# A change to a kernel

A Trainium2 kernel in raw Bass. Each change is traced through the code before it is run; then its result is given, and at the end why.

## The inputs

From the reference program:

~~~python
D_MODEL = 1024
BATCH = 1
SEQ = 256
DEPTH = 2
CTX_LEN = 256
GRID_W = 64
N_MIXERS = 2
N_HEADS = 16
N_KV_HEADS = 4
HEAD_DIM = D_MODEL // N_HEADS
KV_GROUP = N_HEADS // N_KV_HEADS
ROPE_PAIRS_PER_AXIS = HEAD_DIM // 4
ROPE_THETA = 10000.0
Q_BLOCK = 128
CONV_WIDTH = 31
CONV_PAD = CONV_WIDTH // 2
D_FF = (((8 * D_MODEL + 2) // 3 + 255) // 256) * 256
N_CONV_LAYERS = (DEPTH + N_MIXERS - 1) // N_MIXERS
N_ATTN_LAYERS = DEPTH // N_MIXERS
N_MOD = 6
EPS = 1e-6
HEAD_DIM_2 = 64
ROPE_DIMS = HEAD_DIM_2 // 4
ROPE_THETA_2 = 500000.0
CONV_W = 3
CONV_WIDTH_2 = 512
DIFF_HEADS = 4
DIFF_V_DIM = 2 * HEAD_DIM_2
NSA_HEADS = 8
NSA_GROUPS = 2
NSA_HPG = NSA_HEADS // NSA_GROUPS
CMP_BLOCK = 32
CMP_STRIDE = 16
SEL_BLOCK = 64
SEL_TOPK = 16
N_LOCAL_SEL = 2
WINDOW = 512
PHI_HIDDEN = 128
BRANCH_WIDTH = 512
N_BRANCHES = 3
D_FF_2 = 2816
ALPHA = (2 * DEPTH) ** 0.25
BETA = (8 * DEPTH) ** -0.25
LN_EPS = 1e-5
NEG = -1e30
BIG = 1e30
D_IN = sum(COL_SIZES)
def setup_inputs(seed=0):
    out = dict(first_inputs(seed))
    for name, value in second_inputs(seed + 1).items():
        if name != "x":
            out[name + "_2"] = value
    return out
def setup_inputs(seed=0):
    import zlib
    import numpy as np
    out = dict(_drawn_inputs(seed))
    spreads = {}
    factors = {'conv_b_pw1': 8.0,
     'conv_b_dw': 7.356,
     'conv_ln_b': 8.0,
     'conv_b_pw2': 6.771,
     'attn_q_g': 8.0,
     'attn_k_g': 8.0,
     'diff_subln_2': 8.0,
     'nsa_cmp_pos_2': 7.119,
     'ffn_conv_b_2': 6.073}
    for name, (base, spread) in spreads.items():
        noise = np.random.default_rng([zlib.crc32(name.encode()), seed]).standard_normal(out[name].shape)
        drawn = base * np.exp(spread * noise) if base else spread * noise
        out[name] = __import__('jax').numpy.asarray(drawn.astype(out[name].dtype))
    for name, factor in factors.items():
        out[name] = (out[name] * factor).astype(out[name].dtype)
    return out
~~~

## The kernel

This version passes the check below. Parts that the changes do not touch are left out, as marked.

~~~python
import numpy as np
from contextlib import ExitStack
import concourse.bass as bass
from concourse import mybir
F32 = mybir.dt.float32
F32R = mybir.dt.float32r
ACT = mybir.ActivationFunctionType
ALU = mybir.AluOpType
AX = mybir.AxisListType.X
D = 1024
T = 256
FT = 22
# ... lines 13 to 102 left out
def stream_plan():
    out, at = [], 0
    for blk in stream_blocks():
        width = blk[6]
        assert at % PIECE + width <= PIECE
        out.append((at, blk))
        at += width
    assert at % PIECE == 0
    return out, at
def vec_plan():
    off, at = {}, 0
# ... lines 114 to 128 left out
    off, at = {}, 0
# ... lines 130 to 133 left out
class Events:
# ... lines 135 to 139 left out
    def sig(self, name, *points):
        if name not in self.sems:
            self.sems[name] = self.make(name)
        self.value[name] = self.value.get(name, 0) + 1
        for p in points:
            assert not self.final or self.point[p] == (name, self.value[name]), p
            assert self.final or p not in self.point, p
            self.point[p] = (name, self.value[name])
        return self.sems[name]
    def on(self, *point):
        if not self.final:
            return None, 0
        name, v = self.point[point]
        return self.sems[name], v
# ... lines 154 to 158 left out
    def wait_ge(self, s, v):
        if s is not None and v > self.got.get(id(s), 0):
            self.e.wait_ge(s, v)
            self.got[id(s)] = v
# ... lines 163 to 168 left out
class Slots:
    def __init__(self, ev):
        self.ev, self.bufs, self.turn, self.held, self.until, self.before = ev, {}, {}, {}, {}, {}
# ... lines 172 to 174 left out
    def take(self, stage, name, key, *until):
        if not self.ev.final:
# ... lines 177 to 179 left out
            assert key not in self.until, key
            self.held.setdefault((kind, ids[i % len(ids)]), []).append((stage, i, key))
# ... lines 182 to 186 left out
    def settle(self):
        for users in self.held.values():
# ... lines 189 to 191 left out
    def at(self, key):
        if key not in self.until:
            return next(iter(self.until.values()))[1]
        return self.until[key][1]
def build(nc, wstream, vecs_d, const_d, xin, out):
# ... lines 197 to 208 left out
    ctx = ExitStack()
    with ctx:
        def sb(name, shape, dt=F32):
            return ctx.enter_context(nc.sbuf_tensor(name, shape, dt))
        raw = sb("raw", [128, NRAW, PIECE])
        whi = sb("whi", [128, NPIECE, PIECE], F32R)
        wlo = sb("wlo", [128, NPIECE, PIECE], F32R)
        X = sb("X", [128, 2, 8, T])
        Hh = sb("Hh", [128, 4096], F32R)
        Hl = sb("Hl", [128, 4096], F32R)
        Y = sb("Y", [128, 4096])
        VEC = sb("VEC", [128, nvec])
        CON = sb("CON", [128, ncon])
        MOD = sb("MOD", [128, 2, 48, 2])
        MA = sb("MA", [128, 2, 4, 2, 8])
        SM = sb("SM", [128, 256])
        XM = sb("XM", [128, 128])
        csz = sb("csz", [128, 8, 32 + 2 * (MOST - 1)])
        tmpb = sb("tmpb", [128, NTMP, 512])
        rtb = sb("rtb", [128, 2, T])
        def overlay(*specs):
            held = [nc.sbuf_tensor(name, shape, dt) for name, shape, dt in specs]
            got = [h.__enter__() for h in held]
            for h in reversed(held):
                h.__exit__(None, None, None)
            return got
        U, DG = overlay(("U", [128, 8, 2, 286], F32), ("DG", [128, 4, CONV_PE, 32], F32))
        HID = [overlay((f"hid_h{l}", [128, 4096], F32R), (f"hid_l{l}", [128, 4096], F32R)) for l in range(2)]
        K1h, K1l, V1 = overlay(("K1h", [128, 4, 512], F32R), ("K1l", [128, 4, 512], F32R), ("V1", [128, 4, 4, 64], F32))
        MIX = [overlay((f"DQ{l}", [128, 4, T], F32), (f"DK{l}", [128, 4, T], F32), (f"DV{l}", [128, 2, 512], F32),
# ... lines 239 to 245 stand in the diff
        s_vec, s_con, s_rest, s_x, s_out = (ctx.enter_context(nc.semaphore(n)) for n in (
            "vec_landed", "con_landed", "rest_landed", "x_landed", "out_landed"))
        vec_in, con_in, rest_in, x_in = (s_vec, 16), (s_con, 16), (s_rest, 32), (s_x, 32)
        def landed(p):
            return s_raw[p % NRAW], 16 * (p // NRAW + 1)
        slots = Slots(ev)
        slots.place(0, "pm", "bank", [2, 3, 4, 1, 0], [banks[i][:, :] for i in (2, 3, 4, 1, 0)])
        slots.place(0, "pt", "bank", range(5, 7), [b[:, :] for b in banks[5:7]])
        slots.place(0, "pst", "bank", [7], [banks[7][:, :]])
        slots.place(0, "root", "root", range(3), [SM[:, 218 + 8 * i:226 + 8 * i] for i in range(3)])
        slots.place(0, "small", "small", range(8), [SM[:, 16 + 12 * i:28 + 12 * i] for i in range(8)])
        slots.place(-2, "pm", "bank", range(0, 5), [b[:, :] for b in banks[0:5]])
        slots.place(-2, "pt", "bank", range(5, 7), [b[:, :] for b in banks[5:7]])
        slots.place(-2, "pst", "bank", [7], [banks[7][:, :]])
        slots.place(-1, "pm", "bank", [0], [banks[0][:, :]])
        slots.place(-1, "mods", "bank", [1], [banks[1][:, :]])
        slots.place(-1, "norm", "bank", [2, 3], [b[:, :] for b in banks[2:4]])
        slots.place(-1, "conv", "bank", range(4, 8), [b[:, :] for b in banks[4:8]])
        slots.place(0, "dg", "dg", range(len(CHUNKS)), [DG[:, :, i0:i0 + n, :] for i0, n in CHUNKS])
        slots.place(0, "rt", "rt", range(2), [rtb[:, i, :] for i in range(2)])
        def scratch(stage, **rings):
            for name, ids in rings.items():
                slots.place(stage, name, "tmp", ids, [tmpb[:, i, :] for i in ids])
        scratch(1, row=[0], sq=[1, 2, 3], acc=[4], t=[5, 6, 7], s=[8, 9, 10])
        scratch(1.02, part=[4, 5, 6, 7])
        scratch(1.06, ct=[5, 6, 7])
        scratch(1.1, sq=[1, 2, 3, 0], acc=[4], accb=[5], accc=[6], xz=[7, 10], root=[8, 9])
        scratch(1.2, rt=[1, 2, 3, 10], mt=[4, 5, 6, 7])
        scratch(1.25, row=[0])
# ... lines 275 to 304 left out
        def Q1(j):
            return Hh[:, j * 512 + T:(j + 1) * 512], Hl[:, j * 512 + T:(j + 1) * 512]
# ... lines 307 to 316 left out
        def gate_at(m):
            return X[:, 1, m, :] if m < 8 else Y[:, m * T:(m + 1) * T]
# ... lines 319 to 322 left out
        def probs(h):
            return Y[:, 1024 * (h % 4):1024 * (h % 4 + 1)].rearrange("p (s q) -> p s q", s=4)
        def unrolled(l, key):
            o = 2048 + T * (key[0] == "vc")
            return Y[:, o:o + T] if key[0] in ("kc", "vc") else slots.at(("r", l, key))[:, 0:T]
# ... lines 328 to 332 left out
        PC = Y[0:15, 0:2048].rearrange("p (h q) -> p h q", h=8)
# ... lines 334 to 379 left out
        def tensor(e):
# ... lines 381 to 385 left out
            def block(kind):
# ... lines 387 to 389 left out
                assert got == kind, (got, kind, at)
                return p, o, last
            def bank(ring, key, *until):
                for u in slots.take(part[0], ring, key, *until):
                    w.wait_ge(*u)
                return slots.at(key)
            def warm(dst, n):
                w.wait_ge(*con_in)
                for _ in range(n):
                    e.matmul(dst[:, 0:256], con("ident"), CON[:, coff["ident"]:coff["ident"] + 256], start=True, stop=True)
            def lin_first(keys, kt, src, n, high, low, until=None, between=lambda k: None, idle=0, short=()):
                got = [bank("pm", ("lin",) + key, *(until(key) if until else [("ev",) + key])) for key in keys]
                warm(got[0], idle)
                for k in range(kt):
                    xh, xl = src(k)
                    held = []
                    for ti, key in enumerate(keys):
# ... lines 407 to 412 left out
                        held.append((p, last, hi, c))
# ... lines 414 to 421 left out
                    for ti, key in enumerate(keys):
                        p, last, hi, c = held[ti]
# ... lines 424 to 428 left out
            def lin(keys, kt, src, n, xon, until=None, between=lambda k: None, idle=0):
                got = [bank("pm", ("lin",) + key, *(until(key) if until else [("ev",) + key])) for key in keys]
# ... lines 431 to 454 left out
            def lin_tok(key, kind, n, tiles, src, xon, until, between=lambda k: None):
                got = [bank("pm", ("lin", key, s), *until(s)) for s in range(tiles)]
# ... lines 457 to 474 left out
            def mod_half(name, m, half):
                n = MODS[name][1]
                if m == half == 0:
                    w.wait_ge(*on("sil"))
                    bank("pst" if name[0] == "T" or name == "S1" else "pm", ("mod", name), ("row", name))
# ... lines 480 to 503 left out
            def mod_tr(ring="pm"):
# ... lines 505 to 550 left out
            def sums_y(S, R, k):
                if not k:
                    bank("pst", ("stat", S), ("fresh", R))
# ... lines 554 to 560 left out
            def acc_sums(S, n, until=None):
                bank("pst", ("stat", S), until or ("root", S))
# ... lines 563 to 567 left out
            def widen(S, n, *until, ring="pt", r=None, idle=0):
# ... lines 569 to 576 left out
            def spread(S, n, until, root=None):
                b = bank("pt", ("spread", S), *until)
# ... lines 579 to 610 left out
            def norm_sums(k, first, last):
                w.wait_ge(*on("fin", k))
                quarters("cz", Y[:, k * 512:(k + 1) * 512], 512, first, last, ("zsum", k))
# ... lines 614 to 617 left out
            quarters("cs", Y[:, 0:512], 512, True, False, ("zsum", "cs"))
            w.wait_ge(*on("cv", 1))
            quarters("cs", Y[:, 512:1024], 512, False, True, ("sums", "cs"))
# ... lines 621 to 666 left out
            mod_tr("pst")
# ... lines 668 to 673 left out
            def ffn(l, parts, n, S, Yk):
                src = H2 if n == 512 else H1
                j0 = 0
                for pi, cnt in enumerate(parts):
                    ups = [("up", l, j0 + j, s) for j in range(cnt) for s in range(2)]
                    lin_first(ups[:FIRST], 8, src, n, hh(S), hx(S), idle=5 if l == pi == 0 else 0, between=lambda k: bite(1) if pi == 0 and k in ((2,) if l else (2, 3, 4)) else None)
                    for u in ups[FIRST:]:
                        lin([u], 8, src, n, hx(S))
                        if pi == 0 and u is ups[FIRST]:
                            mod_tr("pst")
# ... lines 684 to 706 left out
            def head_spread(key, n):
                b = bank("pt", ("spread", key), ("scaled", key))
# ... lines 709 to 719 left out
            def q_sums(j):
                if j == 0:
                    bank("pst", ("stat", "q"), ("root", "q"))
# ... lines 723 to 727 left out
                i.then_inc(sig("pe_stat", ("sums", ("q", j)), *([("sums", "q")] if j == 7 else [])), 1)
            early = [("q", 0), ("q", 1)]
            lin_first([("k", 0), ("k", 1)] + early, 8, H2, 512, hh("n2"), hx("n2"), idle=4, short=early)
            q_lin(2)
            head_sums(("k", 0), 512, "pst")
            head_sums(("k", 1), 512, "pt")
            lin_tok("v", "w", 256, 4, H2, hx("n2"), lambda s: [("vh", s)], between=key_spreads)
            q_sums(0)
            q_sums(1)
            for j in range(3, 8):
                q_lin(j)
                q_sums(j - 1)
            q_sums(7)
            feed("T0", "T1")
            bite(2)
            def a_scores(n0):
                for n in (n0, n0 + 1):
                    bank("pm", ("as", n), ("aexp", n))
                h, qt = pair_item(n0)
                w.wait_ge(*on("q1l", h // 2))
                g = h // 4
                w.wait_ge(*on("k1l", g // 2))
                w.wait_ge(*on("k1s", g // 2))
                for t in range(3):
                    for n in (n0, n0 + 1):
                        rows = slice(64 * (n % 2), 64 * (n % 2) + 64)
                        q = Q1(h // 2)[t == 1][rows, qt * 128:(qt + 1) * 128]
                        k = (K1l if t == 2 else K1h)[rows, 2 * (g // 2) + (n % 2 != g % 2), :]
                        i = e.matmul(slots.at(("as", n)), q, k, start=t == 0, stop=t == 2)
# ... lines 757 to 763 stand in the diff
                    i = e.transpose(b[:, s * 128:(s + 1) * 128], p[:, s * 128:(s + 1) * 128], con("ident"))
                i.then_inc(sig("pe_att", ("at", n)), 1)
            def a_values(hp):
                b = bank("pm", ("ao", hp), ("otl", hp))
                w.wait_ge(*on("vh", 3))
                for n in range(4 * hp, 4 * hp + 4):
                    w.wait_ge(*on("pt", n))
                for s in range(4):
                    for i_ in range(2):
                        i = e.matmul(b[64 * i_:64 * i_ + 64, 0:T], V1[:, s, hp // 2, :], probs(2 * hp + i_)[:, s, :],
                                     start=s == 0, stop=s == 3)
                i.then_inc(sig("pe_att", ("ao", hp)), 1)
            for P in range(19):
                if P < 16:
                    a_scores(2 * P)
                if P in (0, 1, 2, 4, 6, 8, 10, 12, 14, 17):
                    bite(1)
                if P in (10, 18):
# ... lines 782 to 794 stand in the diff
            singles([("wo", m) for m in range(8)], FIRST, 8, Q1, T, lambda k: [("oth", k)], lambda k: [("otl", k)])
            feed("G")
            b = bank("pst", ("stat", "y2"), ("fresh", "r2"))
            def token_halves(tile, o, first, last, point):
                for c in range(2):
                    i = e.matmul(b[32 * c:32 * c + 32, o:o + 128], con("mean", 0, 32), tile[:, c * 128:(c + 1) * 128],
                                 start=first, stop=last)
                i.then_inc(sig("pe_stat", point), 1)
            w.wait_ge(*on("acc", "y2"))
            token_halves(slots.at(("acc", "y2"))[:, 0:T], 0, True, False, ("asum", "y2"))
            token_halves(slots.at(("acc", "y2"))[:, T:2 * T], 256, False, False, ("asum", "y2c"))
            w.wait_ge(*on("acc", "y2b"))
            token_halves(slots.at(("acc", "y2b")), 128, False, False, ("asum", "y2b"))
            bite(1)
            for k in (6, 7):
                w.wait_ge(*on("sq", "y2", k))
                t = slots.at(("sq", "y2", k))
                token_halves(t[:, 0:T], 0, False, False, ("ysum", k))
                token_halves(t[:, T:2 * T], 256, False, False, ("xsum", "y2", k))
                w.wait_ge(*on("sq", "y2b", k))
                token_halves(slots.at(("sq", "y2b", k)), 128, False, k == 7, ("sums", "y2c") if k == 7 else ("xsum", "y2b", k))
            def widen_halves(S, until, idle):
                b = bank("pt", ("spread", S), until)
                warm(b, idle)
                w.wait_ge(*on("rec", S))
                for c in range(2):
                    i = e.matmul(b[:, c * 128:(c + 1) * 128], con("quad", c, c + 1, 0, 64).broadcast_to((64, 128)),
                                 slots.at(("root", S))[0:64, 0:128], start=True, stop=True)
                i.then_inc(sig("pe_stat", ("spread", S)), 1)
            bite(1)
# ... lines 825 to 829 left out
            for l in range(2):
# ... lines 831 to 841 left out
                def early(i):
# ... lines 843 to 846 left out
                    elif what[0] == "hidden":
                        b = bank("pst", ("hidrow", l), ("hidcopy", l))
# ... lines 849 to 864 left out
                def hidden_sum():
                    b = bank("pst", ("hid", l), ("gelu", l))
# ... lines 867 to 872 left out
                def hidden_w2():
                    gl = slots.at(("gl", l))
                    b = bank("pt", ("cmp", l), ("cmpc", l))
# ... lines 876 to 881 left out
                def d_scores(n):
                    h, qt = n // 2, n % 2
                    nk = 128 * (qt + 1)
                    for m in range(2):
                        b = bank("pm", ("ds", l, n, m), ("dmask", l, n, m))
# ... lines 887 to 890 left out
                def d_turn(n):
                    h, qt = n // 2, n % 2
                    b = bank("pt", ("dt", l, n), ("dte", l, n))
# ... lines 894 to 898 left out
                def d_value(h):
                    b = bank("pm", ("do", l, h), ("doe", l, h))
# ... lines 901 to 906 left out
                def d_sums(h):
                    b = bank("pst", ("dst", l, h), ("dvar", l, h))
# ... lines 909 to 934 left out
                def c_scores(qt):
                    for half in range(2):
                        bank("pm", ("cs", l, qt, half), ("cadd", l, qt, half))
# ... lines 938 to 945 left out
                def c_turn(qt):
                    s3 = slots.at(("cp", l, qt))[:, 0:120].rearrange("p (h n) -> p h n", h=8)
                    w.wait_ge(*on("cn", l, qt))
                    for hh in range(2):
                        b = bank("pt", ("ct", l, qt, hh), ("pc", l, qt, hh))
# ... lines 951 to 953 left out
                def n_scores(n0):
                    w.wait_ge(*on("zr", l, ("nq", 3)))
                    w.wait_ge(*on("kds", l, 1))
                    for n in (n0, n0 + 1):
                        bank("pm", ("ns", l, n), ("nmask", l, n))
# ... lines 959 to 967 left out
                def n_turn(n):
                    h, qt = pair_item(n)
                    b = bank("pt", ("nt", l, n), ("nte", l, n))
# ... lines 971 to 977 left out
                def n_values(hp):
                    b = bank("pm", ("no", l, hp), ("ycl", l, hp))
                    w.wait_ge(*on("pc", l, 1, 1))
                    w.wait_ge(*on("cmpc", l))
                    w.wait_ge(*on("nte", l, 4 * hp + 3))
                    w.wait_ge(*on("vda", l, 1))
                    halves = [(2 * hp + i, b[64 * i:64 * i + 64, 0:T]) for i in range(2)]
# ... lines 985 to 992 left out
                    i_.then_inc(sig("pe_att", ("no", l, hp)), 1)
# ... lines 994 to 1023 left out
                def centered(F, keys, kt, src, xh, xo):
                    b = bank("pt", ("cq", l, F), ("cvar", l, F))
# ... lines 1026 to 1037 left out
                    s = bank("pst", ("mean4", l, F), ("less4", l, F))
# ... lines 1039 to 1048 left out
                    db = bank("pt", ("dmean", l, F), ("lessd", l, F, 7), ("lnd2", l, F))
# ... lines 1050 to 1068 left out
            assert at[False] + at[True] == len(blocks)
        def scalar(e):
# ... lines 1071 to 1073 left out
            def hi_to(key, ahead=None):
                for s in range(nxt[0], reach(key, ahead) + 1):
# ... lines 1076 to 1079 left out
                    e.activation(whi[:, s % NPIECE, :], raw[:, p % NRAW, :], ACT.Copy).then_inc(sig("act_hi", ("hi", p)), 1)
# ... lines 1081 to 1088 left out
            def row(stage, name):
                t = buf(stage, "row", ("row", name), ("modtr", name))
                w.wait_ge(*on("modmm", name))
                e.activation(t, slots.at(("mod", name)), ACT.Copy).then_inc(sig("act_mod", ("row", name)), 1)
# ... lines 1093 to 1110 left out
            def z_square(stage, S, k, slot):
# ... lines 1112 to 1117 left out
                for s in range(2):
                    i = e.activation(t[:, s * T:(s + 1) * T], Y[:, k * 512 + s * T:k * 512 + (s + 1) * T], ACT.Square,
# ... lines 1120 to 1149 left out
            e.activation(XM[:, :], slots.at(("stat", "x0"))[:, 0:128], ACT.Copy).then_inc(sig("act_root", ("xm",)), 1)
# ... lines 1151 to 1163 left out
            for j in range(8):
# ... lines 1165 to 1170 left out
                if 1 <= j <= len(CONV_DVE):
                    k = CONV_DVE[j - 1]
                    w.wait_ge(*on("u", k))
                    e.activation(two(Y[:, k * 512:(k + 1) * 512]), U[:, k, :, 0:T], ACT.Identity, bias=vec("conv_b_dw", k),
                                 scale=vec("conv_w_dw", k)).then_inc(sig("act_tap", ("tap", k, 0)), 1)
            def conv_square(k):
                t = buf(1, "sq", ("sq", "cv", k), ("xsum", "cv", k))
                w.wait_ge(*on("fin", k))
                e.activation(t, Y[:, k * 512:(k + 1) * 512], ACT.Square).then_inc(sig("act_sq", ("sq", "cv", k)), 1)
# ... lines 1180 to 1182 left out
            e.activation(t[:, 0:128], slots.at(("stat", "cs"))[:, 0:128], ACT.Copy, scale=4.0).then_inc(
# ... lines 1184 to 1186 left out
            e.activation(t, slots.at(("spread", "cs")), ACT.Copy, scale=-1.0).then_inc(sig("act_ev", ("shift",)), 1)
# ... lines 1188 to 1193 left out
            e.activation(Y[:, 7 * 512:8 * 512], slots.at(("conv", 3)), ACT.Identity, bias=vec("conv_b_dw", 7)).then_inc(
# ... lines 1195 to 1203 left out
            for k in range(8):
# ... lines 1205 to 1209 left out
                e.activation(H2(k)[0], t, ACT.Copy).then_inc(sig("act_x", ("xh", "cn", k)), 1)
                if k == 1:
                    row(1, "N")
            for m in range(8):
# ... lines 1214 to 1218 left out
                y = Y[:, m * 512:(m + 1) * 512]
# ... lines 1220 to 1230 left out
            def ffn(l, parts, n, Yk, stage):
                j0 = 0
                for pi, cnt in enumerate(parts):
                    def hidden(j):
# ... lines 1235 to 1237 left out
                        e.activation(hid(l, j - j0, n)[0], slots.at(("fs", l, j))[:, 0:n], ACT.Copy).then_inc(
# ... lines 1239 to 1256 left out
                    for m in range(8):
                        y = Y[:, m * 512:m * 512 + n]
                        hi_to(("down", l, pi, m))
                        if pi == 0:
                            w.wait_ge(*on("lin", "down", l, pi, m))
                            e.activation(y, slots.at(("lin", "down", l, pi, m))[:, 0:n], ACT.Copy).then_inc(
# ... lines 1263 to 1282 left out
            def head(key, n):
# ... lines 1284 to 1286 left out
                if key[0] == "k":
                    e.activation(t[:, 0:n], bk, ACT.Copy)
# ... lines 1289 to 1292 left out
            def q_hi(j):
                w.wait_ge(*on("roped", ("q", j)))
                w.wait_ge(*on("lin", "v", 3))
                e.activation(Q1(j)[0], slots.at(("hr", ("q", j)))[:, 0:T], ACT.Copy).then_inc(sig("act_q", ("q1h", j)), 1)
            for m in range(2):
                head(("k", m), 512)
            for j in range(2):
                head(("q", j), T)
            for m in range(2):
                root(("k", m), 8, ("wide", ("k", m)))
            head(("q", 2), T)
            hi_to(("k", 0), 6)
            for m in range(2):
                w.wait_ge(*on("roped", ("k", m)))
                e.activation(K1h[:, 2 * m, :], slots.at(("hr", ("k", m))), ACT.Copy).then_inc(sig("act_q", ("k1h", m)), 1)
            for s in range(4):
                b3 = slots.at(("lin", "v", s))[:, 0:256].rearrange("p (g d) -> p g d", g=4)
                w.wait_ge(*on("lin", "v", s))
                e.activation(V1[:, s, :, :], b3, ACT.Copy).then_inc(sig("act_v", ("vh", s)), 1)
            q_hi(0)
            for j in range(3, 8):
                hi_to(("q", j))
                head(("q", j), T)
                q_hi(j - 2)
            q_hi(6)
            w.wait_ge(*on("sums", "q"))
            e.activation(q_root, slots.at(("stat", "q"))[:, 0:32], ACT.Sqrt, bias=con("eps6")).then_inc(sig("act_root", ("root", "q")), 1)
            preload(ACT.Exp)
            def lam_exp(l):
                o = lam_at[l]
# ... lines 1323 to 1336 stand in the diff
                for n in (2 * P, 2 * P + 1) if P < 16 else ():
                    p = buf(3, "p", ("p", n), ("at", n))
                    sm = slots.at(("asm", n))
                    w.wait_ge(*on("negm", n))
                    e.activation(p, slots.at(("as", n)), ACT.Exp, bias=sm[:, 1:2], scale=q_scale(n), accum_out=sm[:, 2:3]).then_inc(
                        sig("act_att", ("aexp", n)), 1)
                if P == 1:
# ... lines 1344 to 1354 stand in the diff
                    row(3, "T0" if P == 8 else "T1")
                if P in (12, 14, 15, 16, 17):
                    hi_to(("q", 7), (12, 14, 15, 16, 17).index(P) + 1)
            preload(ACT.Sqrt)
            for m in range(8):
                y = Y[:, m * 512:m * 512 + T]
                hi_to(("wo", m))
                w.wait_ge(*on("lin", "wo", m))
                e.activation(y, slots.at(("lin", "wo", m))[:, 0:T], ACT.Copy).then_inc(sig("act_ev", ("ev", "wo", m)), 1)
                w.wait_ge(*on("ev", "wo", m))
                if m == 0:
                    w.wait_ge(*on("ma", 1, 1))
                    t = buf(3.5, "acc", ("acc", "y2"), ("asum", "y2c"))
                else:
                    t = buf(3.5, "sq", ("sq", "y2", m), ("accadd", "y2", m) if m < 6 else ("xsum", "y2", m))
                e.activation(t[:, 0:T], y, ACT.Square)
                e.activation(t[:, T:2 * T], y, ACT.Square, scale=MA[:, 1, 1, 0, m:m + 1]).then_inc(sig("act_sq", ("sq", "y2", m)), 1)
            root_y(3.5, "y2", "r2", 64)
            root_x(3.5, "y2", "r2", 64)
            preload(ACT.Silu)
            for k in range(8):
                modulated("n3", 1, 3, 1, k)
                if k == 5:
                    row(4, "G")
            ffn(1, FFN1, T, "y3", 4)
            hi_to(("down", 1, 1, 7), 5)
            root4("y3", T)
            for k in range(8):
                w.wait_ge(*on("x", "r3", k))
                e.activation(XS(k)[0], X[:, 0, k, :], ACT.Copy).then_inc(sig("act_x", ("xph", k)), 1)
            for l in range(2):
                DQ, DK, DV, NQ, KD, VD, YCh, YCl = MIX[l]
                st = 10 + 10 * l
                def copied(key, *until):
# ... lines 1389 to 1392 left out
                    e.activation(unrolled(l, key), slots.at(("lin", "z", l, key))[:, 0:T], ACT.Copy).then_inc(
# ... lines 1394 to 1400 left out
                for s in range(2):
                    w.wait_ge(*on("lin", dvn, s))
                    e.activation(DV[:, s, :], slots.at(("lin", dvn, s)), ACT.Copy).then_inc(sig("act_ev", ("dv", l, s)), 1)
                hi_to((dvn,), 5)
                def early(i):
# ... lines 1406 to 1412 left out
                    elif what[0] == "values":
                        key = f"val{l}"
                        hi_to((key,))
                        for s in range(2):
# ... lines 1417 to 1419 left out
                            e.activation(VD[:, s, :, :, :], b4, ACT.Copy)
                            e.activation(gate3[:, s, :], bk[:, 256:280], ACT.Tanh, scale=0.5).then_inc(sig("act_ev", ("vda", l, s)), 1)
                    else:
                        t = buf(st + 0.5, "ht", ("hidt", l), ("hid", l))
                        w.wait_ge(*on("hidrow", l))
                        e.activation(t[:, 0:256], slots.at(("hidrow", l))[:, 0:256], ACT.Copy).then_inc(
# ... lines 1426 to 1433 left out
                def hidden_w2():
                    b = slots.at(("cmp", l))
                    w.wait_ge(*on("cmp", l))
                    e.activation(cmp_k, b[:, 0:30], ACT.Copy)
                    e.activation(cmp_v, b[0:15, 64:192], ACT.Copy).then_inc(sig("act_cmp", ("cmpc", l)), 1)
                for n in range(11):
                    if n < len(EARLY) and EARLY[n][0] not in ("values", "hidden"):
                        hi_to(("z", l, EARLY[n]))
                    if 0 <= n - 2 < 8 and n % 2:
                        h = (n - 2) // 2
                        w.wait_ge(*on("do", l, h))
                        e.activation(DQ[:, h, :], slots.at(("do", l, h))[:, 0:T], ACT.Copy).then_inc(sig("act_o", ("doe", l, h)), 1)
# ... lines 1446 to 1450 left out
                    if n < 8:
                        nk = 128 * (n % 2 + 1)
                        p, sm = slots.at(("dp", l, n)), slots.at(("dsm", l, n))
                        for m in range(2):
                            w.wait_ge(*on("dneg", l, n, m))
                            pm = p[:, m * 256:m * 256 + nk]
                            e.activation(pm, pm, ACT.Exp, bias=sm[:, 4 * m + 1:4 * m + 2], scale=-1.0,
                                         accum_out=sm[:, 4 * m + 2:4 * m + 3]).then_inc(sig("act_att", ("dexp", l, n, m)), 1)
# ... lines 1459 to 1464 left out
                    if 0 <= n - 1 < 8:
# ... lines 1466 to 1469 left out
                        e.activation(two(slots.at(("aT", l, h)))[:, 0:qt + 1, qt * 128:(qt + 1) * 128],
                                     slots.at(("dt", l, n - 1))[:, 0:128 * (qt + 1)].rearrange("p (s q) -> p s q", q=128),
                                     ACT.Copy).then_inc(sig("act_att", ("dte", l, n - 1)), 1)
                    if n == 4:
                        hi_to((f"val{l}",), 3)
                    if 0 <= n - 2 < 8 and n % 2:
                        h = (n - 2) // 2
                        w.wait_ge(*on("dsum", l, h))
                        e.activation(dvar[:, 2 * h:2 * h + 2], slots.at(("dst", l, h))[:, 0:2], ACT.Copy).then_inc(
                            sig("act_o", ("dvar", l, h)), 1)
                def late(i):
                    what = LATE[i]
                    if what[0] == "ya":
# ... lines 1483 to 1486 left out
                        e.activation(t[:, 0:T], slots.at(("lin", "ya", l, j, 0))[:, 0:T], ACT.Copy).then_inc(
# ... lines 1488 to 1496 left out
                def ya_hi(j):
                    w.wait_ge(*on("ev", "ya", l, j, 2))
                    e.activation(YA(j)[0], slots.at(("fa", l, j))[:, 0:T], ACT.Copy).then_inc(sig("act_hid", ("yah", l, j)), 1)
# ... lines 1500 to 1503 left out
                def c_out(qt):
                    for hh in range(2):
                        w.wait_ge(*on("ct", l, qt, hh))
                        e.activation(PC[:, hh * 4:hh * 4 + 4, qt * 128:(qt + 1) * 128],
                                     slots.at(("ct", l, qt, hh))[0:15, :].rearrange("p (h q) -> p h q", h=4),
                                     ACT.Copy).then_inc(sig("act_cmp", ("pc", l, qt, hh)), 1)
# ... lines 1510 to 1519 left out
                def n_exp(n):
                    nk = 128 * (pair_item(n)[1] + 1)
                    p, sm = slots.at(("np", l, n)), slots.at(("nsm", l, n))
                    for br in range(2):
                        w.wait_ge(*on("nneg", l, n, br))
                        pb = p[:, br * 256:br * 256 + nk]
                        e.activation(pb, pb, ACT.Exp, bias=sm[:, 4 * br + 1:4 * br + 2], scale=-1.0,
                                     accum_out=sm[:, 4 * br + 2:4 * br + 3]).then_inc(sig("act_att", ("nexp", l, n, br)), 1)
                def n_out(n):
# ... lines 1529 to 1534 left out
                    for br in range(2):
                        i = e.activation(two(slots.at(("nT", l, h, br)))[:, 0:qt + 1, qt * 128:(qt + 1) * 128],
                                         slots.at(("nt", l, n))[:, br * 256:br * 256 + 128 * (qt + 1)].rearrange(
                                             "p (s q) -> p s q", q=128), ACT.Copy)
                    i.then_inc(sig("act_att", ("nte", l, n)), 1)
                def yc_hi(hp):
                    w.wait_ge(*on("no", l, hp))
                    e.activation(YCh[:, hp, :], slots.at(("no", l, hp))[:, 0:T], ACT.Copy).then_inc(sig("act_hid", ("ych", l, hp)), 1)
                for P in range(9):
# ... lines 1544 to 1561 left out
                    if P > 4:
                        w.wait_ge(*on("dnorm", l, P - 5))
                        e.activation(YA(P - 1)[0], DQ[:, P - 5, :], ACT.Copy).then_inc(sig("act_hid", ("yah", l, P - 1)), 1)
                def merged(m):
                    w.wait_ge(*on("mg", l, m))
                    e.activation(Y[:, m * T:(m + 1) * T], slots.at(("mg", l, m))[:, 0:T], ACT.Copy, scale=0.5).then_inc(
                        sig("act_hid", ("mgc", l, m)), 1)
                def merged_hi(k):
                    w.wait_ge(*on("mgc", l, k))
                    w.wait_ge(*on("lin", "mz", l, 7))
                    e.activation(XS(k)[0], Y[:, k * T:(k + 1) * T], ACT.Copy).then_inc(sig("act_x", ("oh", l, k)), 1)
# ... lines 1573 to 1589 left out
                def squares(F, ms):
                    for m in ms:
                        t = buf(st + (3 if F == 1 else 5), "sq", ("csq", l, F, m), ("csum", l, F, m))
                        w.wait_ge(*on("cent", l, F, m))
                        e.activation(t[:, 0:T], Y[:, m * T:(m + 1) * T], ACT.Square).then_inc(sig("act_sq", ("csq", l, F, m)), 1)
                def centered(F, keys, then):
# ... lines 1596 to 1614 left out
                    if l == 1 and F == 2:
                        w.wait_ge(*on("dmean", l, F))
                        e.activation(slots.at(("macc", l, F))[:, 0:T], slots.at(("dmean", l, F))[:, 0:T], ACT.Copy).then_inc(
# ... lines 1618 to 1632 left out
                for pi, cnt in enumerate(FFN1):
# ... lines 1634 to 1637 left out
                    def fh(j):
# ... lines 1639 to 1641 left out
                        e.activation(FH[l][0][:, j - j0, :], slots.at(("cv", l, j))[:, T:2 * T], ACT.Copy).then_inc(
# ... lines 1643 to 1669 left out
        def vector(e):
# ... lines 1671 to 1754 left out
            def residual(R, S, l, slot, segs, pool=True):
# ... lines 1756 to 1768 left out
                for k in range(8):
                    t = buf(stage, "t", ("rt", R, k), ("x", R, k))
                    w.wait_ge(*on("spread", S))
                    for s in range(segs):
                        i = e.scalar_tensor_tensor(out=t[:, s * T:(s + 1) * T], in0=Y[:, k * 512 + s * T:k * 512 + (s + 1) * T],
# ... lines 1774 to 1790 left out
            def xz(stage, S, k, slot, before):
# ... lines 1792 to 1798 left out
                for s in range(2):
                    i = e.scalar_tensor_tensor(out=t[:, s * T:(s + 1) * T], in0=Y[:, k * 512 + s * T:k * 512 + (s + 1) * T],
# ... lines 1801 to 1804 left out
            def residual_norm(stage, R, S, l0, slot0, N, l1, slot1, shift, ready=None, segs=2):
# ... lines 1806 to 1822 left out
                def rt(k, segs=every):
                    t = buf(stage, "rt", ("rt", R, k), ("x", R, k)) if 0 in segs else slots.at(("rt", R, k))
                    w.wait_ge(*on("spread", S))
                    for s in segs:
                        i = e.scalar_tensor_tensor(out=t[:, s * T:(s + 1) * T], in0=Y[:, k * 512 + s * T:k * 512 + (s + 1) * T],
# ... lines 1828 to 1890 left out
            taps = [(k, i) for pair in (CONV_DVE[c:c + 2] for c in range(0, len(CONV_DVE), 2)) for i in range(1, CONVW) for k in pair]
            def tap(n=1):
                for k, i in taps[:n]:
                    y = two(Y[:, k * 512:(k + 1) * 512])
# ... lines 1895 to 1914 left out
            def shift(k):
                y = Y[:, k * 512:(k + 1) * 512]
# ... lines 1917 to 1940 left out
            for k in (4, 6, 5):
                y = Y[:, k * 512:(k + 1) * 512]
# ... lines 1943 to 1959 left out
            def conv_scaled(k):
                t = buf(1.06, "ct", ("ct", k), ("xl", "cn", k))
                w.wait_ge(*on("spread", "cv"))
                e.tensor_tensor(t, Y[:, k * 512:(k + 1) * 512], slots.at(("spread", "cv")), ALU.mult).then_inc(
# ... lines 1964 to 1986 left out
            def ffn(l, parts, n, Yk):
                j0 = 0
                for pi, cnt in enumerate(parts):
# ... lines 1990 to 2012 left out
                    for m in range(8):
                        lo_to(("down", l, pi, m))
                        if pi:
                            y = Y[:, m * 512:m * 512 + n]
# ... lines 2017 to 2065 left out
            def q_lo(j):
                w.wait_ge(*on("q1h", j))
                e.tensor_tensor(Q1(j)[1], slots.at(("hr", ("q", j)))[:, 0:T], f32(Q1(j)[0]), ALU.subtract).then_inc(
                    sig("dve_q", ("q1l", j)), 1)
# ... lines 2070 to 2076 left out
            for m in range(2):
                rope1(("k", m))
            lo_to(("k", 0), 6)
            rope1(("q", 1))
            for m in range(2):
                w.wait_ge(*on("k1h", m))
                e.tensor_tensor(K1l[:, 2 * m, :], slots.at(("hr", ("k", m))), f32(K1h[:, 2 * m, :]), ALU.subtract).then_inc(
                    sig("dve_q", ("k1l", m)), 1)
            q_lo(0)
            for j in range(3, 8):
                lo_to(("q", j))
                rope1(("q", j - 1))
                q_lo(j - 2)
            rope1(("q", 7))
            w.wait_ge(*on("root", "q"))
            e.reciprocal(q_root, q_root).then_inc(sig("dve_rec", ("rec", "q")), 1)
            w.wait_ge(*on("rec", "q"))
            e.tensor_scalar(q_root, q_root, SC, None, ALU.mult).then_inc(sig("dve_rec", ("scale", "q")), 1)
            w.wait_ge(*on("scale", "q"))
            def lam_products(l):
                lv, dl = SM[:, lam_at[l]:lam_at[l] + 4], vec("diff_lambda_2", 4 * l, 4)
                e.tensor_tensor(lv[:, 0:1], dl[:, 0:1], dl[:, 1:2], ALU.mult)
                e.tensor_tensor(lv[:, 1:2], dl[:, 2:3], dl[:, 3:4], ALU.mult).then_inc(sig("dve_lam", ("lamprod", l)), 1)
            def lam_end(l):
                o = lam_at[l]
                w.wait_ge(*on("lamexp", l))
                e.tensor_tensor(SM[:, o + 6:o + 7], SM[:, o + 4:o + 5], SM[:, o + 5:o + 6], ALU.subtract).then_inc(
                    sig("dve_lam", ("lamdiff", l)), 1)
                e.tensor_scalar(SM[:, o + 8:o + 9], vec("diff_subln_2", l), 1.0 - LAM_INIT[l], None, ALU.mult)
                w.wait_ge(*on("lamdiff", l))
# ... lines 2107 to 2112 stand in the diff
            def maxima(P):
                for n in (2 * P, 2 * P + 1) if P < 16 else ():
                    sm = buf(0, "small", ("asm", n), ("pn", n))
                    w.wait_ge(*on("as", n))
                    e.reduce_max(sm[:, 0:1], slots.at(("as", n)), AX).then_inc(sig("dve_att", ("amax", n)), 1)
                    w.wait_ge(*on("amax", n))
                    e.scalar_tensor_tensor(out=sm[:, 1:2], in0=sm[:, 0:1], scalar=-1.0, in1=q_scale(n), op0=ALU.mult,
                                           op1=ALU.mult).then_inc(sig("dve_att", ("negm", n)), 1)
            maxima(0)
            for P in range(18):
                if P == 10:
                    mod_add("T0")
                maxima(P + 1)
                if P in (13, 15, 16, 17):
                    lo_to(("q", 7), (13, 15, 16, 17).index(P) + 1)
                for n in (2 * P, 2 * P + 1) if P < 16 else ():
                    sm = slots.at(("asm", n))
                    w.wait_ge(*on("aexp", n))
                    e.reciprocal(sm[:, 3:4], sm[:, 2:3]).then_inc(sig("dve_att", ("arec", n)), 1)
                    if n % 2:
                        w.wait_ge(*on("arec", n))
                        e.tensor_scalar(slots.at(("p", n)), slots.at(("p", n)), sm[:, 3:4], None, ALU.mult).then_inc(
                            sig("dve_att", ("pn", n)), 1)
                if P > 3 and P % 2 == 0:
                    o_lo(P // 2 - 2)
                if P in (2, 3):
                    q_lo(P + 4)
                if P in (1, 2):
                    lam_products(P - 1)
# ... lines 2142 to 2148 left out
            for m in range(8):
# ... lines 2150 to 2157 left out
                e.scalar_tensor_tensor(out=t[:, 0:T], in0=Y[:, m * 512:m * 512 + T], scalar=MA[:, 1, 1, 0, m:m + 1],
# ... lines 2159 to 2168 left out
            for l in range(2):
# ... lines 2170 to 2335 left out
                def n_scaled(n):
# ... lines 2337 to 2345 left out
                    for br in range(2):
                        pb = p[:, br * 256:br * 256 + nk]
                        i = e.tensor_scalar(pb, pb, sm[:, 10 + br:11 + br], None, ALU.mult)
                    i.then_inc(sig("dve_att", ("nn", l, n)), 1)
                def yc_lo(hp):
                    w.wait_ge(*on("ych", l, hp))
                    e.tensor_tensor(YCl[:, hp, :], slots.at(("no", l, hp))[:, 0:T], f32(YCh[:, hp, :]), ALU.subtract).then_inc(
                        sig("dve_ya", ("ycl", l, hp)), 1)
# ... lines 2354 to 2379 left out
                def merged_lo(k):
                    w.wait_ge(*on("oh", l, k))
                    e.tensor_tensor(XS(k)[1], Y[:, k * T:(k + 1) * T], f32(XS(k)[0]), ALU.subtract).then_inc(
# ... lines 2383 to 2409 left out
                def centered(F, keys, then):
                    stage = st + (3 if F == 1 else 5)
                    def ysl(m):
                        return Y[:, m * T:(m + 1) * T]
# ... lines 2414 to 2506 left out
                for pi, cnt in enumerate(FFN1):
# ... lines 2508 to 2540 left out
                    if pi == 0:
                        for m in range(8):
                            lo_to(keys[m])
                            w.wait_ge(*on("lin", *keys[m]))
                            e.scalar_tensor_tensor(out=Y[:, m * T:(m + 1) * T], in0=X[:, 0, m, :], scalar=ALPHA,
# ... lines 2546 to 2551 left out
        def gpsimd(e):
# ... lines 2553 to 2607 left out
            for l in range(2):
# ... lines 2609 to 2622 left out
                def centered(F, keys):
                    stage = st + (3 if F == 1 else 5)
                    def ysl(m):
                        return Y[:, m * T:(m + 1) * T]
                    lo_to(keys[4])
                    lo_to(keys[5])
                    for u in slots.take(stage, "ds", ("ds", l, F), ("dmean", l, F)):
                        w.wait_ge(*u)
                    ds = slots.at(("ds", l, F))[:, 0:T]
                    w.wait_ge(*on("cent", l, F, 5))
                    e.tensor_tensor(ds, ysl(4), ysl(5), ALU.add).then_inc(sig("pool_ds", ("ds5", l, F)), 1)
                    w.wait_ge(*on("ds5", l, F))
                    w.wait_ge(*on("cent", l, F, 6))
                    e.tensor_tensor(ds, ds, ysl(6), ALU.add).then_inc(sig("pool_ds", ("ds6", l, F)), 1)
                    lo_to(keys[7], 5)
                    if l == 1 and F == 2:
                        w.wait_ge(*on("dcopy"))
                        w.wait_ge(*on("csum", l, F, 7))
                        for k in range(5, 8):
                            e.tensor_tensor(ysl(k), ysl(k), slots.at(("macc", l, F))[:, 0:T], ALU.subtract).then_inc(
                                sig("pool_ds", ("lessd", l, F, k)), 1)
                        return
                    b = "ln1_b_2" if F == 1 else "ln2_b_2"
                    for k in range(8):
                        w.wait_ge(*on("lnt", l, F, k))
                        e.tensor_tensor(X[:, 0, k, :], slots.at(("lnt", l, F, k))[:, 0:T],
                                        vec(b, l * 8 + k).broadcast_to((128, T)), ALU.add).then_inc(
                            sig("pool_x", ("lnx", l, F, k)), 1)
                centered(1, [("wo2", l, m) for m in range(8)])
                lo_to(("down2", l, 0, 7), 0)
                lo_to(("up2", l, FT - 1, 1), 4)
                centered(2, [("down2", l, 1, m) for m in range(8)])
        dry = Dry()
# ... lines 2656 to 2661 stand in the diff
        def _(e):
            sync(e)
        @block.scalar
        def _(e):
            scalar(e)
        @block.vector
        def _(e):
            vector(e)
        @block.gpsimd
        def _(e):
            gpsimd(e)
        @block.tensor
        def _(e):
            tensor(e)
def const_array():
    off, n = const_plan()
    c = np.zeros((128, n), np.float32)
    def put(name, a):
        c[:, off[name]:off[name] + a.shape[1]] = a
    i = np.arange(128)
    put("ident", np.eye(128))
    put("quad", (i[:, None] // 32 == np.arange(4)[None, :]) / 32.0)
    put("blocks", (i[:, None] % 32 == np.arange(32)[None, :]).astype(np.float32))
    put("ones", np.ones((128, 128)))
    put("mean", np.full((128, 128), 1.0 / 1024))
    put("mean4", np.full((128, 128), 1.0 / 512))
    put("mean128", np.full((128, 128), 1.0 / 128))
    put("mean64", (i[:, None] // 64 == i[None, :] // 64) / 64.0)
    f = np.float32
# ... lines 2691 to 2736 left out
    for at, (kind, name, idx, r0, c0, n, width) in plan:
# ... lines 2738 to 2749 left out
def kernel(**inputs):
# ... lines 2751 to 2755 left out
    arrays = {
# ... lines 2757 to 2759 left out
        "xin": np.stack([feat(a["x"]), feat(a["ctx"])]),
# ... lines 2761 to 2768 left out
~~~

## The check

Each version is built for the chip and then run in the instruction-level simulator with its race detector on. The run must end, and the outputs must be finite and agree with the reference within bounds. A version can fail by a data race, a semaphore race, a deadlock, NaN or inf, wrong values, a read of memory that it has not written, or a refusal by the build. The simulator fills memory that was never written with NaN and refuses most reads of bytes that still belong to an earlier tile. The race detector takes semaphore waits and drains, with what follows from them, as order. Queue order serves between TensorE's matmuls and transposes, except in the row-tile case below; on another engine it does not order a compute instruction's write after an earlier compute instruction's read, whatever the distance. It also counts as data races, when nothing orders them, two engines on one PSUM bank and 32-partition quadrant, reads included; two matmuls from different row tiles of one tiling mode into one bank and quadrant; and two Pool instructions in which different Q7 cores both read or both write the same 16 partitions, the cores being counted from each operand's start partition. A wait on an engine's compute instruction covers its earlier compute instructions. Most reads of SBUF or PSUM bytes last written under another tensor's name are refused, padding included.

## Change 1, to the kernel above

~~~diff
--- before.py
+++ after.py
@@ -239,7 +239,9 @@
                        (f"NQ{l}", [128, 4, T], F32), (f"KD{l}", [128, 2, 2, T], F32), (f"VD{l}", [128, 2, 2, 2, 64], F32),
                        (f"YCh{l}", [128, 4, T], F32R), (f"YCl{l}", [128, 4, T], F32R)) for l in range(2)]
         FH = [overlay((f"fh{l}", [128, 16, T], F32R), (f"fl{l}", [128, 16, T], F32R)) for l in range(2)]
-        banks = [ctx.enter_context(nc.psum_tensor(f"pb{i}", [128, 512], F32)) for i in range(8)]
+        banks = [ctx.enter_context(nc.psum_tensor(f"pb{i}", [128, 512], F32)) for i in range(5)]
+        pair = ctx.enter_context(nc.psum_tensor("pb56", [128, 1024], F32))
+        banks += [pair[:, 0:512], pair[:, 512:1024], ctx.enter_context(nc.psum_tensor("pb7", [128, 512], F32))]
         ev = Events(lambda name: ctx.enter_context(nc.semaphore(name)))
         sig, on, now = ev.sig, ev.on, ev.now
         s_raw = [ctx.enter_context(nc.semaphore(f"raw_landed{i}")) for i in range(NRAW)]
@@ -757,7 +759,7 @@
                         if t == 2:
                             i.then_inc(sig("pe_att", ("as", n)), 1)
             def a_turn(n):
-                b = bank("pt", ("at", n), ("pt", n))
+                b = slots.at(("at", n))
                 p = slots.at(("p", n))
                 w.wait_ge(*on("pn", n))
                 for s in range(4):
@@ -782,13 +784,15 @@
                     mod_tr()
                 if P in (4, 6):
                     l = P // 2 - 2
-                    b = bank("pt", ("lamsum", l), ("lamexp", l))
+                    b = bank("pm", ("lamsum", l), ("lamexp", l))
                     w.wait_ge(*on("lamprod", l))
                     e.matmul(b[:, 0:2], con("ones"), SM[:, lam_at[l]:lam_at[l] + 2], start=True, stop=True).then_inc(
                         sig("pe_stat", ("lamsum", l)), 1)
                 if P > 3 and P % 2 == 0:
                     a_values(P // 2 - 2)
                 if 0 <= P - 2 < 16:
+                    for n in (2 * P - 3, 2 * P - 4):
+                        bank("pt", ("at", n), ("pt", n))
                     a_turn(2 * P - 3)
                     a_turn(2 * P - 4)
             assert not pend and not ends
@@ -1323,14 +1327,17 @@
                 w.wait_ge(*on("lamsum", l))
                 e.activation(SM[:, o + 4:o + 6], slots.at(("lamsum", l))[:, 0:2], ACT.Exp).then_inc(sig("act_lam", ("lamexp", l)), 1)
             def turned(P):
-                for n in (2 * P - 3, 2 * P - 4) if 0 <= P - 2 < 16 else ():
+                if 0 <= P - 2 < 16:
+                    n = 2 * P - 4
                     h, qt = pair_item(n)
+                    w.wait_ge(*on("at", n + 1))
                     w.wait_ge(*on("at", n))
                     if h >= 4:
                         w.wait_ge(*on("ao", h // 2 - 2))
-                    e.activation(probs(h)[:, :, qt * 128:(qt + 1) * 128],
-                                 slots.at(("at", n)).rearrange("p (s q) -> p s q", s=4), ACT.Copy).then_inc(
-                        sig("act_att", ("pt", n)), 1)
+                    both = Y[:, 1024 * (h % 4):1024 * (h % 4) + 2048].rearrange("p (h s q) -> p h s q", h=2, s=4)
+                    e.activation(both[:, :, :, qt * 128:(qt + 1) * 128],
+                                 pair[:, :].rearrange("p (h s q) -> p h s q", h=2, s=4), ACT.Copy).then_inc(
+                        sig("act_att", ("pt", n), ("pt", n + 1)), 1)
             for P in range(20):
                 if P == 15:
                     turned(P)
@@ -1344,11 +1351,6 @@
                     q_hi(7)
                 if P in (4, 6):
                     lam_exp(P // 2 - 2)
-                if P > 3 and P % 2 == 0 and P < 20:
-                    hp = P // 2 - 2
-                    if hp < 8:
-                        w.wait_ge(*on("ao", hp))
-                        e.activation(Q1(hp)[0], slots.at(("ao", hp))[:, 0:T], ACT.Copy).then_inc(sig("act_o", ("oth", hp)), 1)
                 if P != 15:
                     turned(P)
                 if P in (8, 17):
@@ -2107,6 +2109,8 @@
                 e.tensor_scalar(SM[:, o + 7:o + 8], SM[:, o + 6:o + 7], LAM_INIT[l], None, ALU.add).then_inc(
                     sig("dve_lam", ("lam", l)), 1)
             def o_lo(hp):
+                w.wait_ge(*on("ao", hp))
+                e.tensor_copy(Q1(hp)[0], slots.at(("ao", hp))[:, 0:T]).then_inc(sig("dve_q", ("oth", hp)), 1)
                 w.wait_ge(*on("oth", hp))
                 e.tensor_tensor(Q1(hp)[1], slots.at(("ao", hp))[:, 0:T], f32(Q1(hp)[0]), ALU.subtract).then_inc(
                     sig("dve_q", ("otl", hp)), 1)
@@ -2656,6 +2660,7 @@
         for engine in (tensor, scalar, vector, gpsimd, sync):
             engine(dry)
         slots.settle()
+        assert all(key[1] % 2 == 0 for _, _, key in slots.held["bank", 5] if key[0] == "at")
         ev.restart(True)
         block = ctx.enter_context(nc.Block())
         @block.sync
~~~

### Trace

1. The hunks in order.
   - Banks: banks 5 and 6 become halves of one PSUM tensor `pb56` [128, 1024]; bank 7 keeps its own tensor. `banks[5]` and `banks[6]` are now slices (APs).
   - `a_turn`: `bank("pt", ...)` becomes `slots.at(("at", n))`.
   - The tensor loop: `lamsum` moves from ring `pt` to `pm`; both `pt` banks are taken ahead of the two turns, 2P-3 first.
   - `turned`: one ACT copy of [128, 2, 4, 128] over both banks signals `("pt", n)` and `("pt", n+1)` together.
   - The ACT `oth` copy is removed; `o_lo` on VectorE does it with `tensor_copy` into `Q1(hp)[0]` (F32R) and waits on `ao`.
   - A build-time assert on the keys held in bank 5.

2. PSUM layout. Tensors are allocated in the order pb0..pb4 (5 × 2 KiB), pb56 (4 KiB), pb7 (2 KiB): 16 KiB, exactly eight banks. pb56 starts at 10 KiB, a bank boundary, so each half is one bank. The slots lists use `b[:, :]` on `banks[5:7]`, which is a slice of an AP, and `banks[7][:, :]`, which is a tensor as before. Code such as `slots.at(...)[:, 0:T]` already slices APs. Matmul outputs stay within one half.

3. Which item goes to which bank? `pair_item` is left out; a_scores has `h, qt = pair_item(n0)` and `rows = slice(64 * (n % 2), ...)` for n0 and n0+1, so a pair is two heads, h and h+1, with the same qt. `a_values(hp)` uses items 4hp..4hp+3 and heads 2hp, 2hp+1, which agrees: n = 4hp + 2qt + i. For n = 2P-4, an even number, h is even; head h+1 is n+1 = 2P-3.

4. Parity of the banks. The combined copy reads pair half 0 as head h, so even n must be in bank 5. The takes go (2P-3, 2P-4): odd first. If the ring's counter were even at that point, odd n would land in bank 5. The parity depends on how many `pt` takes came before, and that count runs through omitted lines. The new assert `all(key[1] % 2 == 0 for _, _, key in slots.held["bank", 5] if key[0] == "at")` settles it at build: either every even item is in bank 5 or the build stops. Between at-takes no other `pt` take may occur in odd number. With `lamsum` moved to `pm`, the loop's own takes on `pt` are two per trip; `bite` and `mod_tr()` use "pm" by default ("mod" takes `"pst" if name[0] == "T" ... else "pm"`). `mod_tr` default ring is "pm".

5. Can the start parity be counted? The visible stage-0 `pt` takes near the attention are `head_sums(("k", 1), 512, "pt")`, the `spread` takes through `head_spread`, and perhaps `widen` in other places with `ring="pt"`. The residual norms before take several more. No complete count can be formed. The order 2P-3 before 2P-4 is the passing code's turn order, and the author wrote an assert that states the parity wanted; the reversed take order fits a parity chosen to make bank 6 first. Moving `lamsum` removes the shift it would have caused at P = 4 and P = 6.

6. `("at", n)` key in `held`: items are `(stage, i, key)`, as `append((stage, i, key))` shows, and `kind` is "bank", `ids[i]` is 5. The key `("bank", 5)` exists since `range(5, 7)` gives ints. Other keys with first element "at"? The attention's only. The assert reads well-formed data.

7. Moved takes and slots. In `bank`, a take waits for the previous holder's release. At P the take of ("at", 2P-3) waits for ("pt", of an item of trip P-1), the one copy of trip P-1. That copy waits for `at` of items 2P-5 and 2P-6, both issued in PE's trip P-1. No cycle. In the first trip P = 2 the previous holders are earlier `spread` users.

8. Does the first turn now write bank 6 while ACT reads the pair? Both takes precede both turns, so both releases have been waited for; the release is one semaphore value covering both banks. Conversely ACT waits `on("at", n + 1)` and `on("at", n)`. The `at` signals go up in `pe_att` in the order n+1, n, so the wait on n covers both. No bank collision.

9. `sig("act_att", ("pt", n), ("pt", n + 1))` gives both points the same value; one increment. `Events.sig` accepts several points. `a_values` waits `on("pt", n)` for four items: fine.

10. The combined destination. `Y[:, 1024*(h%4) : +2048]` with h even: h%4 is 0 or 2, so columns 0..2047 or 2048..4095, inside 4096. Viewed "(h s q)" with s=4, q=256, then q sliced by qt*128. This equals `probs(h)` and `probs(h+1)`. The source "(h s q)" has h=2, s=4, q=128 over 1024: bank stride 512 merges. Destination is partition plus three free dims (2, 4, 128), strides 1024, 256, 1: h and s merge as 4·256 = 1024, so at most three dims. An ACT read across two banks is legal: the advanced-details page of the Trainium skill states that one instruction may read multiple PSUM banks.

11. WAR on `probs` in Y: `if h >= 4: w.wait_ge(*on("ao", h // 2 - 2))`. Heads h, h+1 share h//2, so the wait covers both. For h = 4, ao 0 read probs 0 and 1. ao(0) is issued at PE P = 4; the copy for h = 4 is n = 8, P = 6. Good.

12. The removed ACT block carried a wait on `ao`. ACT's own waits lost: for `wait on ao hp` at P = 4, 6, ... The later `turned` for h>=4 has its own wait. Other ACT writes that leaned on it? The `row` and `p` writes have their own takes, `q_hi(7)` its own waits. `oth` was signalled from act_o at ACT; now dve_q.

13. `o_lo` on VectorE: `tensor_copy` PSUM to SBUF F32R with fp32 input, rounding; then wait `oth`, then the subtraction. That is a same-engine RAW with a semaphore. WAR on `Q1(hp)[0]`: old readers are a_scores matmuls for heads 2hp, 2hp+1. VectorE waits `on("ao", hp)`, a PE instruction after the scores of those items (trip 2P: items 4hp..4hp+3 at P = 2hp, 2hp+1; ao at P = 2hp+4). Ordered. `q_lo` also read Q1(hp)[0] on VectorE itself: for hp, that read finished long before, and PE waited on `q1l`, then the ao wait transitively covers it.

14. Writer order: q_hi on ACT wrote Q1 hi; PE waited q1l, which follows q1h. Closed by the same `ao` wait.

15. Does dve_q stay in order? `sig("dve_q", ("q1l"...))`, `oth`, `otl` all come from VectorE; one engine, one semaphore. `singles(..., lambda k: [("oth", k)], lambda k: [("otl", k)])` waits on PE for both. Fine. act_o continues later for `doe`; its values are recounted by `Events`.

16. `ao` lifetime: take until `("otl", hp)`. Previously ACT and VectorE both read; now VectorE only, so bank pressure is no worse in kind. ACT and VectorE do not share the bank any longer.

17. Deadlock through the added `pm` take of `lamsum`. The `pm` ring of stage 0 has [2, 3, 4, 1, 0], five banks. At PE P = 4: a_scores(8) takes two (as 8, 9); bite perhaps takes one; `lamsum` one; `ao` one. Each waits for the holder five takes back. lamsum 0 waits for a holder such as as 6 or 5 (until `aexp`), issued in trip P-1 or earlier. ACT reaches aexp 6, 7 in its trip 3, needing negm, VectorE maxima(3), which VectorE does at P = 2. No dependence on PE beyond P = 3.

18. Release of lamsum is `lamexp`, in ACT's trip 4 after its exps of items 8 and 9. PE trip 5 or 6 may need it: as 10, 11 at P = 5 are the second and third takes after lamsum (ao 0 first), as 12, 13 in P = 6 the fourth and fifth. as 13 waits for lamexp 0 at the earliest. ACT in trip 4 before lam_exp needs negm 8, 9 (VectorE trip 3) and slots of ring `p`, released by `at`. No cycle. ao 0 is released by otl 0: VectorE P = 4, after `maxima(5)`, which needs as 10, 11 from PE P = 5. as 10, 11 take the second and third slots after ao 0; ao's own slot recurs five takes later: as 10, 11, then P = 6: bite 1 (mod accumulations hold one bank, or none per bite), as 12, 13, lamsum 1.

19. Tightest: VectorE at trip P runs `maxima(P + 1)` before `o_lo`. So otl of hp, at VectorE P = 2hp+4, needs as of PE trip P+1. PE after ao (trip P) takes: as 2(P+1), two; then trip P+2's as: third and fourth; lamsum the fifth at P = 6, waiting for otl 0 or so. VectorE trip 4 needs as 10, 11 and aexp 8, 9: met. Formerly the order of `otl` was the same, since o_lo stood in the same VectorE place. Long-held `mod` banks: "T0", "T1" use `pst`. No cycle found.

20. Does `turned` now come later on ACT than before relative to oth? Trip 15 still calls `turned(15)` first. The `pn` wait: VectorE trip P multiplies both; signalled for odd n only in the `if n % 2` line's indentation as printed, where `pn` for n even would be unsignalled unless the inner block spans. `if n % 2: wait arec`, then `tensor_scalar ... pn` may be under the `if`; as printed the scale sits at the `w.wait_ge` level.

21. Correction to step 20: the nesting there is in untouched, passing code, with omitted-free text; `on(("pn", n))` for even n would fail with a KeyError in the base too, unless the printed indentation differs. The change does not touch it.

22. Weighing. No race, no cycle and no illegal operand was found. The riskiest new access is the two-bank ACT read, closed by ACT's waits on `("at", n + 1)` and `("at", n)` with both takes ahead of the turns. The remaining risk is bank parity, which cannot be counted here: a wrong one would stop the build by the assert, and a slice of a slice for the bank views is the smaller risk. The forecast is a pass.

Verdict before the run: it passes the check (chance of passing: 77 in 100).

### Result

The version passed the check. It also gave the right result on a Trainium2 chip.

## Why change 1 passed

A near version deadlocked:

~~~text
DeadlockException: Deadlock detected!
simulate(): machine quiescent with 27 timeline(s) still parked — deadlock:
  core 0 I-13833: parked on SemWait { wait: SyncWait { sync_type: semaphore, id: 118, ant_name: Some("act_mod"), wait_mode: sem_ge_imm, wait_value: Some(8), wait_reg: None }, receive_overhead_ns: 12 }
  core 0 I-2041: parked on SemWait { wait: SyncWait { sync_type: semaphore, id: 113, ant_name: Some("pe_stat"), wait_mode: sem_ge_imm, wait_value: Some(64), wait_reg: None }, receive_overhead_ns: 8 }
[cut]
~~~

From that version to this one:

~~~diff
--- before.py
+++ after.py
@@ -785,5 +785,5 @@
                 if P in (4, 6):
                     l = P // 2 - 2
-                    b = bank("pst", ("lamsum", l), ("lamexp", l))
+                    b = bank("pm", ("lamsum", l), ("lamexp", l))
                     w.wait_ge(*on("lamprod", l))
                     e.matmul(b[:, 0:2], con("ones"), SM[:, lam_at[l]:lam_at[l] + 2], start=True, stop=True).then_inc(
@@ -792,5 +792,5 @@
                     a_values(P // 2 - 2)
                 if 0 <= P - 2 < 16:
-                    for n in (2 * P - 4, 2 * P - 3):
+                    for n in (2 * P - 3, 2 * P - 4):
                         bank("pt", ("at", n), ("pt", n))
                     a_turn(2 * P - 3)
@@ -2661,4 +2661,5 @@
             engine(dry)
         slots.settle()
+        assert all(key[1] % 2 == 0 for _, _, key in slots.held["bank", 5] if key[0] == "at")
         ev.restart(True)
         block = ctx.enter_context(nc.Block())
~~~

The easiest place to break is the new home of `lamsum`. `pt` can no longer hold it, because each trip must put even items in bank 5 and odd items in bank 6 for the joint copy. `bank("pm", ("lamsum", l), ("lamexp", l))` uses a five-bank ring. At P = 4 lamsum 0 gets the slot of `as` 5, freed by `aexp` 5 in ACT trip 2, so nothing later is needed.

The near version took `pst`, whose only bank is 7. `feed("T0", "T1")` and `bite(2)` run before the loop, and `mod_half` takes `pst` for T0 until `("row", "T0")`. ACT copies that row only in trip 8 (`"T0" if P == 8`), after `lam_exp(0)` in trip 4 has waited for `lamsum`. So the tensor queue waits for the row and ACT waits for `lamsum`. The message fits: likely `act_mod` >= 8 is the tensor queue's wait and `pe_stat` >= 64 is ACT's; it does not name the engines. The rule, that a bank is reused only after its holder's release, comes from `take` and `bank`.

The flipped take order and the assert guard bank parity. The near version's order is not run past its deadlock.

Bank collisions between the tensor queue and ACT are closed by taking both `pt` banks before either turn, and by ACT's waits on both `at` points.

The trace in hindsight. Steps 17 to 19 decided it: `lamsum` on `pm` was followed against `aexp`, `lamexp` and `otl` without a cycle.

False in step 18: "as 10, 11 take the second and third slots after ao 0". They are the first and second after ao 0, the second and third after lamsum 0; step 19 counts rightly.

False in step 20: "VectorE trip P multiplies both". The printed `tensor_scalar` is under `if n % 2`, so only odd items. Step 21's "would fail with a KeyError in the base too" is false: the base passes, so `pn` for even items is signalled in left-out lines.

Steps 3, 5 and 6 rested on left-out lines: `pair_item`, the earlier `pt` takes and other keys. The pass settles the parity doubt and the slice-of-slice views.

To carry over. When a temporary moves to another PSUM ring, find who holds that ring's banks at that moment and whether their release comes, on the releasing engine, after a wait for the temporary itself. When one instruction reads a pair of slots, check that the take count and order fix which slot each item gets.
